# Moving the second output projection's weight-residual splits to GpSimd, and re-gating ScalarE's tile squares

A Trainium2 kernel in raw Bass, reviewed for correctness before it was run.

## The reference

~~~python
import jax, jax.numpy as jnp
from jax import lax
import numpy as np
D_MODEL = 1024
BATCH = 1
SEQ = 512
DEPTH = 2
DEC_BATCH = 8
DEC_SEQ = 4
PAST_LEN = 2048
PAGE_SIZE = 128
N_MIXERS = 2
N_LRU_LAYERS = (DEPTH + 1) // 2
N_SWA_LAYERS = DEPTH // 2
D_RNN = D_MODEL
LRU_BLOCKS = 8
LRU_BLOCK = D_RNN // LRU_BLOCKS
CONV_W = 4
LRU_C = 8.0
N_HEADS = 16
HEAD_DIM = 64
N_KV_HEADS = 2
GROUP = N_HEADS // N_KV_HEADS
WINDOW = 128
BLK = WINDOW
QKV_DIM = (N_HEADS + 2 * N_KV_HEADS) * HEAD_DIM
D_FF = 4 * D_MODEL
ALPHA = (2.0 * DEPTH) ** 0.25
BETA = (8.0 * DEPTH) ** -0.25
LN_EPS = 1e-5
kernel_name = 'hybrid_rglru_swa_sink_decoder_step'
def layer_norm(x, g, b):
    xf = x.astype(jnp.float32)
    mu = jnp.mean(xf, axis=-1, keepdims=True)
    var = jnp.mean(jnp.square(xf - mu), axis=-1, keepdims=True)
    return ((xf - mu) * lax.rsqrt(var + LN_EPS) * g.astype(jnp.float32) + b.astype(jnp.float32)).astype(x.dtype)
def squared_relu_mlp(x, w_up, w_down):
    return jnp.square(jax.nn.relu(x @ w_up)) @ w_down
def recurrent_mixer(x, h0, conv_buf, w_x, b_x, w_y, b_y, conv_w, conv_b,
                    w_ga, b_ga, w_gi, b_gi, lam, w_out, b_out):
    B, T, _ = x.shape
    y = jax.nn.gelu(x @ w_y + b_y, approximate=True)
    u = x @ w_x + b_x
    upad = jnp.concatenate([conv_buf.astype(u.dtype), u], axis=1)
    xc = conv_b + sum(conv_w[k] * upad[:, k:k + T] for k in range(CONV_W))
    new_buf = upad[:, T:]
    xb = xc.reshape(B, T, LRU_BLOCKS, LRU_BLOCK)
    r = jax.nn.sigmoid(jnp.einsum('btni,nij->btnj', xb, w_ga) + b_ga).reshape(B, T, D_RNN)
    gi = jax.nn.sigmoid(jnp.einsum('btni,nij->btnj', xb, w_gi) + b_gi).reshape(B, T, D_RNN)
    log_a = -LRU_C * r.astype(jnp.float32) * jax.nn.softplus(-lam.astype(jnp.float32))
    a = jnp.exp(log_a)
    mult = jnp.sqrt(-jnp.expm1(2.0 * log_a))
    bterm = mult * (gi * xc).astype(jnp.float32)
    bterm = bterm.at[:, 0].add(a[:, 0] * h0.astype(jnp.float32))
    def combine(left, right):
        a1, b1 = left
        a2, b2 = right
        return a1 * a2, a2 * b1 + b2
    _, h = lax.associative_scan(combine, (a, bterm), axis=1)
    out = (h.astype(x.dtype) * y) @ w_out + b_out
    return out, h[:, -1].astype(x.dtype), new_buf
def split_qkv(x, w_qkv, b_qkv):
    B, T, _ = x.shape
    qkv = x @ w_qkv + b_qkv
    nq = N_HEADS * HEAD_DIM
    nk = N_KV_HEADS * HEAD_DIM
    q = qkv[..., :nq].reshape(B, T, N_KV_HEADS, GROUP, HEAD_DIM) * (HEAD_DIM ** -0.5)
    k = qkv[..., nq:nq + nk].reshape(B, T, N_KV_HEADS, HEAD_DIM)
    v = qkv[..., nq + nk:].reshape(B, T, N_KV_HEADS, HEAD_DIM)
    return q, k, v
def softmax_with_sink(scores, mask, sink):
    s = jnp.where(mask, scores, -jnp.inf)
    m = jnp.maximum(jnp.max(s, axis=-1, keepdims=True), sink)
    p = jnp.exp(s - m)
    return p / (jnp.sum(p, axis=-1, keepdims=True) + jnp.exp(sink - m))
def swa_prompt(x, w_qkv, b_qkv, sinks, w_o, b_o):
    B, S, _ = x.shape
    NB = S // BLK
    q, k, v = split_qkv(x, w_qkv, b_qkv)
    qb = q.reshape(B, NB, BLK, N_KV_HEADS, GROUP, HEAD_DIM)
    kb = k.reshape(B, NB, BLK, N_KV_HEADS, HEAD_DIM)
    vb = v.reshape(B, NB, BLK, N_KV_HEADS, HEAD_DIM)
    def band(t):
        prev = jnp.concatenate([jnp.zeros_like(t[:, :1]), t[:, :-1]], axis=1)
        return jnp.concatenate([prev, t], axis=2)
    kband, vband = band(kb), band(vb)
    scores = jnp.einsum('bnqkgd,bnskd->bnkgqs', qb, kband).astype(jnp.float32)
    blk0 = jnp.arange(NB)[:, None] * BLK
    qpos = blk0 + jnp.arange(BLK)[None, :]
    kpos = blk0 - BLK + jnp.arange(2 * BLK)[None, :]
    diff = qpos[:, :, None] - kpos[:, None, :]
    mask = (diff >= 0) & (diff < WINDOW) & (kpos[:, None, :] >= 0)
    sink = sinks.astype(jnp.float32).reshape(N_KV_HEADS, GROUP)[None, None, :, :, None, None]
    probs = softmax_with_sink(scores, mask[None, :, None, None], sink)
    o = jnp.einsum('bnkgqs,bnskd->bnqkgd', probs.astype(v.dtype), vband)
    out = o.reshape(B, S, N_HEADS * HEAD_DIM) @ w_o + b_o
    keep = min(WINDOW, S)
    return out, k[:, S - keep:], v[:, S - keep:]
def swa_sample(x, cache_k, cache_v, w_qkv, b_qkv, sinks, w_o, b_o):
    B, T, _ = x.shape
    w_buf = cache_k.shape[1]
    q, k, v = split_qkv(x, w_qkv, b_qkv)
    k_all = jnp.concatenate([cache_k.astype(k.dtype), k], axis=1)
    v_all = jnp.concatenate([cache_v.astype(v.dtype), v], axis=1)
    scores = jnp.einsum('bqkgd,bskd->bkgqs', q, k_all).astype(jnp.float32)
    qpos = PAST_LEN + jnp.arange(T)
    kpos = jnp.concatenate([PAST_LEN - w_buf + jnp.arange(w_buf), PAST_LEN + jnp.arange(T)])
    diff = qpos[:, None] - kpos[None, :]
    mask = (diff >= 0) & (diff < WINDOW)
    sink = sinks.astype(jnp.float32).reshape(N_KV_HEADS, GROUP)[None, :, :, None, None]
    probs = softmax_with_sink(scores, mask, sink)
    o = jnp.einsum('bkgqs,bskd->bqkgd', probs.astype(v.dtype), v_all)
    out = o.reshape(B, T, N_HEADS * HEAD_DIM) @ w_o + b_o
    return out, k_all[:, T:], v_all[:, T:]
def setup_inputs(seed: int = 0) -> dict:
    key = jax.random.key(seed)
    ks = iter(jax.random.split(key, 40))
    nrm = lambda shape, scale: jax.random.normal(next(ks), shape, jnp.float32) * scale
    w_buf = min(WINDOW, PAST_LEN)
    a0 = jax.random.uniform(next(ks), (N_LRU_LAYERS, D_RNN), jnp.float32, minval=0.9, maxval=0.999)
    return {
        'x_prompt': nrm((BATCH, SEQ, D_MODEL), 1.0),
        'x_sample': nrm((DEC_BATCH, DEC_SEQ, D_MODEL), 1.0),
        'state_lru_h': nrm((N_LRU_LAYERS, DEC_BATCH, D_RNN), 0.5),
        'state_lru_conv': nrm((N_LRU_LAYERS, DEC_BATCH, CONV_W - 1, D_RNN), 1.0),
        'cache_swa_k': nrm((N_SWA_LAYERS, DEC_BATCH, w_buf, N_KV_HEADS, HEAD_DIM), 1.0),
        'cache_swa_v': nrm((N_SWA_LAYERS, DEC_BATCH, w_buf, N_KV_HEADS, HEAD_DIM), 1.0),
        'lru_w_x': nrm((N_LRU_LAYERS, D_MODEL, D_RNN), D_MODEL ** -0.5),
        'lru_b_x': nrm((N_LRU_LAYERS, D_RNN), 0.01),
        'lru_w_y': nrm((N_LRU_LAYERS, D_MODEL, D_RNN), D_MODEL ** -0.5),
        'lru_b_y': nrm((N_LRU_LAYERS, D_RNN), 0.01),
        'lru_conv_w': nrm((N_LRU_LAYERS, CONV_W, D_RNN), CONV_W ** -0.5),
        'lru_conv_b': nrm((N_LRU_LAYERS, D_RNN), 0.01),
        'lru_w_ga': nrm((N_LRU_LAYERS, LRU_BLOCKS, LRU_BLOCK, LRU_BLOCK), LRU_BLOCK ** -0.5),
        'lru_b_ga': nrm((N_LRU_LAYERS, LRU_BLOCKS, LRU_BLOCK), 0.01),
        'lru_w_gi': nrm((N_LRU_LAYERS, LRU_BLOCKS, LRU_BLOCK, LRU_BLOCK), LRU_BLOCK ** -0.5),
        'lru_b_gi': nrm((N_LRU_LAYERS, LRU_BLOCKS, LRU_BLOCK), 0.01),
        'lru_lam': jnp.log(a0) - jnp.log1p(-a0),
        'lru_w_out': nrm((N_LRU_LAYERS, D_RNN, D_MODEL), BETA * D_RNN ** -0.5),
        'lru_b_out': nrm((N_LRU_LAYERS, D_MODEL), 0.01),
        'swa_w_qkv': nrm((N_SWA_LAYERS, D_MODEL, QKV_DIM), D_MODEL ** -0.5),
        'swa_b_qkv': nrm((N_SWA_LAYERS, QKV_DIM), 0.02),
        'swa_sinks': nrm((N_SWA_LAYERS, N_HEADS), 1.0),
        'swa_w_o': nrm((N_SWA_LAYERS, N_HEADS * HEAD_DIM, D_MODEL), BETA * (N_HEADS * HEAD_DIM) ** -0.5),
        'swa_b_o': nrm((N_SWA_LAYERS, D_MODEL), 0.01),
        'mlp_w_up': nrm((DEPTH, D_MODEL, D_FF), D_MODEL ** -0.5),
        'mlp_w_down': nrm((DEPTH, D_FF, D_MODEL), BETA * D_FF ** -0.5),
        'ln1_g': 1.0 + nrm((DEPTH, D_MODEL), 0.01),
        'ln1_b': nrm((DEPTH, D_MODEL), 0.01),
        'ln2_g': 1.0 + nrm((DEPTH, D_MODEL), 0.01),
        'ln2_b': nrm((DEPTH, D_MODEL), 0.01),
    }
def reference(x_prompt, x_sample, state_lru_h, state_lru_conv, cache_swa_k, cache_swa_v,
              lru_w_x, lru_b_x, lru_w_y, lru_b_y, lru_conv_w, lru_conv_b,
              lru_w_ga, lru_b_ga, lru_w_gi, lru_b_gi, lru_lam, lru_w_out, lru_b_out,
              swa_w_qkv, swa_b_qkv, swa_sinks, swa_w_o, swa_b_o,
              mlp_w_up, mlp_w_down, ln1_g, ln1_b, ln2_g, ln2_b):
    xp, xs = x_prompt, x_sample
    h_p, conv_p, k_p, v_p = [], [], [], []
    h_s, conv_s, k_s, v_s = [], [], [], []
    for i in range(DEPTH):
        j = i // N_MIXERS
        if i % N_MIXERS == 0:
            params = (lru_w_x[j], lru_b_x[j], lru_w_y[j], lru_b_y[j], lru_conv_w[j], lru_conv_b[j],
                      lru_w_ga[j], lru_b_ga[j], lru_w_gi[j], lru_b_gi[j], lru_lam[j],
                      lru_w_out[j], lru_b_out[j])
            h0 = jnp.zeros((xp.shape[0], D_RNN), xp.dtype)
            buf0 = jnp.zeros((xp.shape[0], CONV_W - 1, D_RNN), xp.dtype)
            mp, hp, cp = recurrent_mixer(xp, h0, buf0, *params)
            ms, hs, cs = recurrent_mixer(xs, state_lru_h[j], state_lru_conv[j], *params)
            h_p.append(hp); conv_p.append(cp); h_s.append(hs); conv_s.append(cs)
        else:
            params = (swa_w_qkv[j], swa_b_qkv[j], swa_sinks[j], swa_w_o[j], swa_b_o[j])
            mp, kp, vp = swa_prompt(xp, *params)
            ms, ks_, vs_ = swa_sample(xs, cache_swa_k[j], cache_swa_v[j], *params)
            k_p.append(kp); v_p.append(vp); k_s.append(ks_); v_s.append(vs_)
        xp = layer_norm(ALPHA * xp + mp, ln1_g[i], ln1_b[i])
        xs = layer_norm(ALPHA * xs + ms, ln1_g[i], ln1_b[i])
        xp = layer_norm(ALPHA * xp + squared_relu_mlp(xp, mlp_w_up[i], mlp_w_down[i]), ln2_g[i], ln2_b[i])
        xs = layer_norm(ALPHA * xs + squared_relu_mlp(xs, mlp_w_up[i], mlp_w_down[i]), ln2_g[i], ln2_b[i])
    return (xp, xs,
            jnp.stack(h_p), jnp.stack(conv_p), jnp.stack(k_p), jnp.stack(v_p),
            jnp.stack(h_s), jnp.stack(conv_s), jnp.stack(k_s), jnp.stack(v_s))
_drawn_inputs = setup_inputs
def setup_inputs(seed=0):
    import zlib
    import numpy as np
    out = dict(_drawn_inputs(seed))
    spreads = {}
    factors = {'lru_b_y': 21.574,
     'lru_b_ga': 24.629,
     'lru_b_gi': 8.0,
     'lru_b_out': 7.281,
     'swa_sinks': 47.957,
     'swa_b_o': 29.162,
     'ln1_g': 3.982,
     'ln1_b': 10.005,
     'ln2_g': 3.832,
     'ln2_b': 11.801,
     'swa_b_qkv': 8.0}
    for name, (base, spread) in spreads.items():
        noise = np.random.default_rng([zlib.crc32(name.encode()), seed]).standard_normal(out[name].shape)
        drawn = base * np.exp(spread * noise) if base else spread * noise
        out[name] = __import__('jax').numpy.asarray(drawn.astype(out[name].dtype))
    for name, factor in factors.items():
        out[name] = (out[name] * factor).astype(out[name].dtype)
    return out
~~~

## The kernel before

This version passed the check below.

Parts that the change does not touch are left out, as marked.

~~~python
import numpy as np
import concourse.bass as bass
from concourse import mybir
from contextlib import ExitStack
F32 = mybir.dt.float32
F32R = mybir.dt.float32r
ALU = mybir.AluOpType
ACT = mybir.ActivationFunctionType
AX = mybir.AxisListType
D = 1024
SEQ, DEC_B, DEC_T = 512, 8, 4
NS = DEC_B * DEC_T
TOK = SEQ + NS
KT = D // 128
DFF = 4 * D
CHUNKS = DFF // 512
WIN = 128
NB = SEQ // WIN
NKV, GRP, HD = 2, 8, 64
CONV = 4
ALPHA = float(4.0 ** 0.25)
EPS = 1e-5
GELU_IN = 1.0 / 0.044715
GELU_OUT = 0.044715 * float(np.sqrt(2.0 / np.pi))
NEG = -1.0e30
HALF = [(0, 256), (256, TOK - 256)]
HW = TOK - 256
VEC = {}
# ... lines 29 to 35 left out
NVEC = _at
# ... lines 37 to 40 left out
BESIDE = [(2,), (3, 4), (5, 6), (7,)]
STAGES = 4
SLOTS = 8
BANKS = 8
def build(nc, xp_t, xs_t, vec, w_y, w_x, w_ga, w_gi, w_out, w_qkv, w_o, w_up, w_down,
          ck_t, cache_k, cache_v, y_t, small, k_p, v_p, k_s, v_s):
    ctx = ExitStack()
    with ctx:
# ... lines 49 to 114 left out
        bank = ctx.enter_context(nc.psum_tensor("bank", [128, BANKS, 512], F32))
        def sem(name):
            return ctx.enter_context(nc.semaphore(name))
# ... lines 118 to 171 left out
        def plan_mlp(l):
# ... lines 173 to 175 left out
            plan_tiles("down", 2 * l + 1)
        def unit_of(name, L, h, m):
            return mark[(name, L, h, 0 if m < 2 else 2)] + (m if m < 2 else m - 2)
        plan_tiles("o", 0)
# ... lines 180 to 187 left out
        plan(("ln", 3, 1), "AV")
        def read_by(n, who):
            return sum(1 for r in reader[:n] if r == who)
        yv, xv, ov, qv, pv = (w.rearrange("(k p) c -> p k c", p=128) for w in (w_y, w_x, w_out, w_qkv, w_o))
# ... lines 192 to 252 left out
        def _(sp):
            def load(j, src, i=None, per=0):
                if i is None:
                    if j >= STAGES:
                        sp.wait_ge(s_wlo, j - STAGES + 1)
                else:
                    sp.wait_ge(s_wlo, i * per + (j - STAGES + 1))
                n = int(np.prod(src.shape[1:]))
                dst = stage[:, j % STAGES, 0:n]
# ... lines 262 to 292 left out
            for p in range(4):
# ... lines 294 to 300 left out
                j = job_at[("gates", p)][0]
                sp.wait_ge(s_wlo, j - STAGES + 1)
                dst = stage[:, j % STAGES, 0:512].rearrange("p (b g c) -> p b g c", b=2, g=2)
                for n, w in enumerate((w_ga, w_gi)):
# ... lines 305 to 323 left out
        for j, (kind, _) in enumerate(jobs):
            count[j % STAGES] += 32 if kind == "g" else 16
            arrivals.append(count[j % STAGES])
        def split_targets(j):
            kind, w = jobs[j]
            if kind == "g":
# ... lines 330 to 333 left out
        def _(act):
            A = nc.scalar.activation
# ... lines 336 to 340 left out
            def split(js, i=None, per=0, per_units=0, freed=0):
                for j in js:
                    hi, _, raw = split_targets(j)
                    kind, w = jobs[j]
                    if i is None:
                        act.wait_ge(s_arrived[j % STAGES], arrivals[j])
                        if kind == "w" and w >= SLOTS:
                            act.wait_ge(s_unit, free_at[w - SLOTS])
                        if kind == "g" and j >= 14:
                            act.wait_ge(s_unit, mark[("gate", 2 * ((j - 4) // 5) - 3)] + 4)
                    else:
                        act.wait_ge(s_arrived[j % STAGES], i * (16 * per // STAGES) + arrivals[j])
                        act.wait_ge(s_unit, i * per_units + freed)
                    A(hi, raw, ACT.Copy).then_inc(s_whi, 1)
            def unit(n):
                act.wait_ge(s_unit, n + 1)
# ... lines 357 to 376 left out
            def chain(s):
# ... lines 378 to 381 left out
                for t in range(2):
# ... lines 383 to 385 left out
                    A(th_g[:, t, :n], unit(m0 + 2 * t + 1)[:, :n], ACT.Tanh, bias=dv[:, 1, m:m + 1], scale=0.5)\
                        .then_inc(s_evA, 1)
                act.wait_ge(s_evA, read_by(m0 + 4, "A"))
                for t in range(2):
                    m = 2 * p + t
# ... lines 391 to 414 left out
            def gelu_in(s, t):
# ... lines 416 to 418 left out
                if t:
                    act.wait_ge(s_evA, read_by(mark[("y", s)] + 2, "A"))
                    if s >= 1:
                        act.wait_ge(s_gy, s)
                    A(sq[:, :, :n], z[:, s % 2, :, :n], ACT.Square).then_inc(s_gsq, 1)
            def gelu_tanh(s):
                _, n = HALF[s % 2]
                act.wait_ge(s_gin, s + 1)
                A(sq[:, :, :n], sq[:, :, :n], ACT.Tanh, scale=GELU_OUT).then_inc(s_gth, 1)
            for s in range(8):
                _, n = HALF[s % 2]
                act.wait_ge(s_halo, s + 1)
                copy_u(s, 0)
                if s:
                    split(next_jobs(s)[:1])
                copy_u(s, 1)
                if s == 0:
                    x_split(1)
                    split([4])
                    split(next_jobs(s)[:1])
                    act.wait_ge(s_sp, 1)
                    A(tiny[:, 2, :], tiny[:, 1, :], ACT.Exp, scale=-1.0).then_inc(s_spe, 1)
                if s == 1:
                    act.wait_ge(s_dv, 1)
                if s >= 1:
                    gelu_tanh(s - 1)
                if s >= 2:
                    chain_hi(s - 2)
                if s >= 1:
                    last = chain(s - 1)
                act.wait_ge(s_conv, s + 1)
                if s >= 1:
                    act.wait_ge(s_unit, mark[("gate", s - 1)] + 4)
                A(xc_hi[:, :, :n], xc[s % 2][:, :, :n], ACT.Copy).then_inc(s_xchi, 1)
                if s >= 2:
                    act.wait_ge(s_plo, s - 1)
                gelu_in(s, 0)
                if s >= 1:
                    chain_root(s - 1, last)
                gelu_in(s, 1)
                split(next_jobs(s)[1:])
            chain_hi(6)
            split(range(job_at[("o", 0, 1)][0], job_at[("o", 0, 1)][0] + 4))
            gelu_tanh(7)
            chain_root(7, chain(7))
            chain_hi(7)
            def square(L, h, m):
                c0, n = HALF[h]
                pos = tile_pos(L, h, m)
                act.wait_ge(s_s1, pos + 1)
                if pos >= 2:
                    act.wait_ge(s_s2, pos - 1)
                A(sqt[:, pos % 2, :n], acc[:, m, c0:c0 + n], ACT.Square).then_inc(s_sqt, 1)
            def norm_stats(L, h):
                _, n = HALF[h]
                m0 = mark[("ln", L, h)]
                idx = 2 * L + h
                if idx:
                    act.wait_ge(s_xhat, 4 * idx)
                A(mean[:, :n], unit(m0)[:, :n], ACT.Copy).then_inc(s_evA, 1)
                act.wait_ge(s_var, idx + 1)
                A(rstd[:, :n], msq[:, :n], ACT.Sqrt).then_inc(s_std, 1)
            def norm_apply(L, h, beside=lambda t: None):
                c0, n = HALF[h]
                idx = 2 * L + h
                for k in range(KT):
                    act.wait_ge(s_xhat, 4 * idx + k // 2 + 1)
                    g, b = V("ln_g", L * KT + k), V("ln_b", L * KT + k)
                    xhat = acc[:, k, c0:c0 + n]
                    if L < 3:
                        A(x_hi[:, k, c0:c0 + n], xhat, ACT.Identity, bias=b, scale=g).then_inc(s_yhi, 1)
                        if 8 * idx + k >= 2:
                            act.wait_ge(s_ylo, 8 * idx + k - 1)
                        A(y_tmp[:, k % 2, :n], xhat, ACT.Identity, bias=b, scale=g).then_inc(s_y, 1)
                    elif k % 2 == 0:
                        A(xhat, xhat, ACT.Identity, bias=b, scale=g).then_inc(s_yout[0], 1)
                    if k % 2:
                        beside(k // 2)
            def tiles(L, early, late):
                def beside(t):
                    for m in BESIDE[t]:
                        square(L, 1, m)
                    split(late[t:t + 1])
                for m in range(KT):
                    split(early[m:m + 1])
                    square(L, 0, m)
                square(L, 1, 0)
                square(L, 1, 1)
                norm_stats(L, 0)
                norm_apply(L, 0, beside)
            def up(l, q, c=0, i=0):
                c0, n = HALF[q // 4]
                n0 = mark[("up", l)] + 24 * c + q
                t0 = (CHUNKS * l + c) * 8 + q
                act.wait_ge(s_unit, i * 24 + (n0 + 1))
                act.wait_ge(s_hsq, i * 8 + (t0 + 1))
                A(relu[:, q % 2, :n], bank[:, n0 % BANKS, :n], ACT.Relu).then_inc(s_evA, 1)
                act.wait_ge(s_evA, i * 8 + read_by(n0 + 1, "A"))
                A(m_hi[:, q % 4, c0:c0 + n], relu[:, q % 2, :n], ACT.Square).then_inc(s_hhi, 1)
            def mlp(l):
                j0 = job_at[("mlp", l)][0]
                split(range(j0 + 4, j0 + 6))
                norm_stats(2 * l, 1)
# ... lines 522 to 536 left out
            def qkv(g, h, ts=range(4)):
                c0, n = HALF[h]
                for t in ts:
# ... lines 540 to 544 left out
                    else:
# ... lines 546 to 549 left out
                        A(q_tile(i - 2)[:, c0:c0 + 256], src[:, 0:256], ACT.Identity, bias=bq, scale=HD ** -0.5)\
                            .then_inc(s_evA, 1)
            qj = [job_at[("qkv", g)][0] for g in range(3)]
            split(range(qj[1], qj[1] + 2))
            norm_stats(1, 1)
# ... lines 555 to 567 left out
            A(kv_new[:, :, :], bank[0:NS, score_bank(1) + 1, 128:384].rearrange("p (n d) -> p n d", n=2), ACT.Copy)\
                .then_inc(s_tokc, 1)
            oj = job_at[("o", 1, 0)][0]
            def exponentials(T):
                w = step_width(T)
# ... lines 573 to 579 left out
            qkv(2, 1, range(2))
            for it in range(17 + 2):
                if it + 1 < 17:
                    exponentials(it + 1)
                if it < 17:
                    act.wait_ge(s_pt, it + 1)
                    if it >= 2:
                        act.wait_ge(s_pv, it - 1)
                    ins = A(probs_t[:, it % 2, 0, :], bank[:, trans_bank(0), :], ACT.Copy)
                    if step_width(it) > WIN:
                        ordered(ins)
                        rows = NS if it == 16 else 128
                        ins = A(probs_t[0:rows, it % 2, 1, :], bank[0:rows, trans_bank(1), :], ACT.Copy)
                    ins.then_inc(s_pt_read, 1)
                if it >= 2:
                    act.wait_ge(s_pv, it - 1)
                    dst, src = mixed(it - 2, x_hi)
                    A(dst, src, ACT.Copy).then_inc(s_ohi, 1)
                if it % 2 == 0 and it < 16:
# ... lines 599 to 604 left out
        def _(dve):
# ... lines 606 to 611 left out
            def split(js, i=None, per=0):
                for j in js:
                    hi, lo, raw = split_targets(j)
                    dve.wait_ge(s_whi, j + 1 if i is None else i * per + (j + 1))
                    vt.tensor_tensor(lo, raw, hi.bitcast(F32), ALU.subtract).then_inc(s_wlo, 1)
            def unit(n):
                dve.wait_ge(s_unit, n + 1)
                return bank[:, n % BANKS, :]
            def x_split(h, ks=range(4)):
                c0, n = HALF[h]
                for k in ks:
                    dve.wait_ge(s_xhi, 4 * h + k + 1)
                    vt.tensor_tensor(x_lo[:, 2 * k:2 * k + 2, c0:c0 + n], acc[:, 2 * k:2 * k + 2, c0:c0 + n],
                                     x_hi[:, 2 * k:2 * k + 2, c0:c0 + n].bitcast(F32), ALU.subtract).then_inc(s_xlo, 1)
            vt.memset(ones[:, :], 1.0 / D).then_inc(s_const, 1)
            vt.memset(zeros[:, :], 0.0).then_inc(s_const, 1)
# ... lines 628 to 677 left out
            def gated(s):
                _, n = HALF[s % 2]
                dve.wait_ge(s_evA, read_by(mark[("gate", s)] + 4, "A"))
                vt.scalar_tensor_tensor(th_g[:, :, :n], th_g[:, :, :n], 1.0, xc[s % 2][:, :, :n], ALU.add, ALU.mult)\
                    .then_inc(s_gated, 1)
# ... lines 683 to 774 left out
            def tile_done(L, h, m, src, n_read):
                c0, n = HALF[h]
                if n_read > 8:
                    dve.wait_ge(s_evV, n_read - 8)
                vt.tensor_tensor(acc[:, m, c0:c0 + n], src[:, :n], acc[:, m, c0:c0 + n], ALU.add)\
                    .then_inc(s_evV, 1)
                pos = tile_pos(L, h, m)
                dve.wait_ge(s_evV, n_read)
                if pos:
                    dve.wait_ge(s_s1, pos)
                s1 = sums[h][0]
                vt.tensor_tensor(s1[:, :n], acc[:, m, c0:c0 + n], zeros[:, :n] if m == 0 else s1[:, :n], ALU.add)\
                    .then_inc(s_s1, 1)
            def norm_stats(L, h):
                _, n = HALF[h]
                m0 = mark[("ln", L, h)]
                idx = 2 * L + h
                dve.wait_ge(s_evA, read_by(m0 + 1, "A"))
                ordered(vt.tensor_tensor(msq[:, :n], mean[:, :n], mean[:, :n], ALU.mult))
                vt.tensor_tensor(msq[:, :n], unit(m0 + 1)[:, :n], msq[:, :n], ALU.subtract).then_inc(s_evV, 1)
                dve.wait_ge(s_evV, read_by(m0 + 2, "V"))
                vt.tensor_scalar(msq[:, :n], msq[:, :n], 0.0, EPS, ALU.max, ALU.add).then_inc(s_var, 1)
            def norm_apply(L, h, beside=lambda t: None):
# ... lines 798 to 803 left out
                def low(k):
# ... lines 805 to 807 left out
                    vt.tensor_tensor(x_lo[:, k, c0:c0 + n], y_tmp[:, k % 2, :n],
                                     x_hi[:, k, c0:c0 + n].bitcast(F32), ALU.subtract).then_inc(s_ylo, 1)
                for t in range(2):
                    seq[0] += 1
                    vt.tensor_tensor(pair(acc, t), pair(acc, t), wide(mean), ALU.subtract).then_inc(s_seqV, 1)
                dve.wait_ge(s_std, idx + 1)
                ordered(vt.reciprocal(rstd[:, :n], rstd[:, :n]))
# ... lines 815 to 824 left out
            def add_tile(name, L, h, m):
                n0 = unit_of(name, L, h, m)
                tile_done(L, h, m, unit(n0), read_by(n0 + 1, "V"))
            def tiles(name, L, early, late):
                def beside(t):
# ... lines 830 to 842 left out
            def up(l, q, c=0, i=0):
                c0, n = HALF[q // 4]
                n0 = mark[("up", l)] + 24 * c + q
                t0 = (CHUNKS * l + c) * 8 + q
                dve.wait_ge(s_evA, i * 8 + read_by(n0 + 1, "A"))
                dve.wait_ge(s_hlo, i * 8 + (t0 + 1))
                vt.tensor_tensor(h_sq[:, q % 2, :n], relu[:, q % 2, :n], relu[:, q % 2, :n], ALU.mult)\
# ... lines 850 to 852 left out
                vt.tensor_tensor(m_lo[:, q % 4, c0:c0 + n], h_sq[:, q % 2, :n],
                                 m_hi[:, q % 4, c0:c0 + n].bitcast(F32), ALU.subtract).then_inc(s_hlo, 1)
            def mlp(l):
                j0 = job_at[("mlp", l)][0]
                split(range(j0 + 4, j0 + 6))
                norm_stats(2 * l, 1)
# ... lines 859 to 866 left out
                with dve.Fori(0, CHUNKS - 1) as i:
                    for q in range(16):
# ... lines 869 to 872 left out
                        dve.wait_ge(s_unit, i * 24 + (n0 + 1))
                        dve.wait_ge(s_evV, i * 16 + (read_by(n0, "V") - 8))
                        vt.tensor_tensor(acc[:, q % 8, c0:c0 + n], bank[:, n0 % BANKS, :n],
                                         acc[:, q % 8, c0:c0 + n], ALU.add).then_inc(s_evV, 1)
                    for q in range(8):
                        if q % 2 == 0:
                            split([j0 + 12 + q // 2], i, 8)
                        up(l, q, 1, i)
                tiles("down", 2 * l + 1, next_slabs(("qkv", 0)) if l == 0 else (), ())
            dve.wait_ge(s_res0, 2)
            tiles("o", 0, (), next_slabs(("mlp", 0)))
            mlp(0)
            qj = job_at[("qkv", 1)][0]
            split(range(qj, qj + 2))
            norm_stats(1, 1)
            norm_apply(1, 1, lambda t: split(range(qj + 1 + t, qj + 2 + t)) if t in (1, 2) else None)
            split(range(qj + 4, qj + 6))
            oj = job_at[("o", 1, 0)][0]
            def mask_max(T):
                w = step_width(T)
# ... lines 893 to 898 left out
                if T < 16:
                    mk = V("mask", 2 * WIN - w, w).rearrange("p (o c) -> p o c", o=1).broadcast_to([128, 4, w])
                    vt.tensor_tensor(pr, src, mk, ALU.add).then_inc(s_sm, 1)
                else:
                    mk = V("mask_rows", 0, 2 * w).rearrange("p (b c) -> p b c", b=2)
                    for v in range(2):
                        ins = vt.tensor_tensor(pr[:, 2 * v:2 * v + 2, :], src[:, 2 * v:2 * v + 2, :], mk, ALU.add)
                        if v == 0:
                            seq[0] += 1
                            ins.then_inc(s_seqV, 1)
                    ins.then_inc(s_sm, 1)
                sink = V("sinks", 4 * (T % 4), 4) if T < 16 else V("sink_rows", 0, 4)
                dve.wait_ge(s_sm, T + 1)
                ordered(vt.tensor_reduce(st[:, 0, :], pr, AX.X, ALU.max))
                ordered(vt.tensor_tensor(st[:, 0, :], st[:, 0, :], sink, ALU.max))
                seq[0] += 1
                vt.tensor_tensor(st[:, 3, :], sink, st[:, 0, :], ALU.subtract).then_inc(s_seqV, 1)
                vt.tensor_scalar(st[:, 1, :], st[:, 0, :], -1.0, None, ALU.mult).then_inc(s_max, 1)
            def denominators(T):
                st = stat[:, T % 2]
                dve.wait_ge(s_exp, T + 1)
                ordered(vt.tensor_tensor(st[:, 5, :], st[:, 2, :], st[:, 4, :], ALU.add))
                ordered(vt.reciprocal(st[:, 6, :], st[:, 5, :]))
                if T >= 2:
                    dve.wait_ge(s_pt, T - 1)
                for e in range(4):
                    ins = vt.tensor_scalar(scale_by[:, T % 2, e, :], V("ident", 0, 128), st[:, 6, e:e + 1], None,
                                           ALU.mult)
                    if e < 3:
                        seq[0] += 1
                        ins.then_inc(s_seqV, 1)
                ins.then_inc(s_diag, 1)
            mask_max(0)
            mask_max(1)
            denominators(0)
            for it in range(17 + 2):
                if it + 2 < 17:
                    mask_max(it + 2)
                if it + 1 < 17:
                    denominators(it + 1)
                if it >= 2:
                    dve.wait_ge(s_ohi, it - 1)
                    dst, src = mixed(it - 2, x_lo)
                    hi, _ = mixed(it - 2, x_hi)
                    vt.tensor_tensor(dst, src, hi.bitcast(F32), ALU.subtract).then_inc(s_olo, 1)
                if it % 2 == 0 and it < 16:
                    split([oj + it // 2])
            dve.wait_ge(s_res, 8 * 4)
            tiles("o", 2, (), next_slabs(("mlp", 1)))
            mlp(1)
            norm_stats(3, 1)
            norm_apply(3, 1)
        @block.gpsimd
        def _(pool):
            pt = nc.gpsimd
            seq = [0]
            pool.wait_ge(s_vec, 16)
            def residual0(h):
                c0, n = HALF[h]
                for k in range(KT):
                    pool.wait_ge(s_xlo, 4 * h + k // 2 + 1)
                    ins = pt.tensor_scalar(acc[:, k, c0:c0 + n], acc[:, k, c0:c0 + n], ALPHA, V("b_out", k),
                                           ALU.mult, ALU.add)
                    if k < KT - 1:
                        ins.then_inc(s_seqP, 1)
                ins.then_inc(s_res0, 1)
            residual0(0)
            def low_product(s):
                p, (c0, n) = s // 2, HALF[s % 2]
                pool.wait_ge(s_phi, s + 1)
                pt.tensor_tensor(m_lo[:, 2 * p:2 * p + 2, c0:c0 + n], z[:, s % 2, :, :n],
                                 m_hi[:, 2 * p:2 * p + 2, c0:c0 + n].bitcast(F32), ALU.subtract).then_inc(s_plo, 1)
            for s in range(8):
                p, h = s // 2, s % 2
                c0, n = HALF[h]
                pool.wait_ge(s_evA, read_by(mark[("x", s)] + 2, "A"))
                if s >= 2:
                    pool.wait_ge(s_gated, s - 1)
                    pool.wait_ge(s_xclo, s - 1)
                xcs = xc[s % 2]
                for t in range(2):
                    m = 2 * p + t
                    ins = pt.tensor_scalar(xcs[:, t, 0:256], u[:, t, 0:256], V("conv_w", m), V("conv_b", m),
                                           ALU.mult, ALU.add)
                    if h == 1:
                        ins.then_inc(s_seqP, 1)
                        ins = pt.tensor_scalar(xcs[:, t, 256:n].rearrange("p (b t) -> p b t", t=DEC_T),
                                               us[:, t, :, 0:DEC_T], V("conv_w", m), V("conv_b", m),
                                               ALU.mult, ALU.add)
                    if t == 0:
                        ins.then_inc(s_seqP, 1)
                ins.then_inc(s_conv0, 1)
                if s >= 2:
                    low_product(s - 2)
                pool.wait_ge(s_xchi, s + 1)
                if s:
                    pool.wait_ge(s_unit, mark[("gate", s - 1)] + 4)
                pt.tensor_tensor(xc_lo[:, :, :n], xcs[:, :, :n], xc_hi[:, :, :n].bitcast(F32), ALU.subtract)\
                  .then_inc(s_xclo, 1)
                if s == 0:
# ... lines 999 to 1001 left out
            def add_square(L, h, m):
                _, n = HALF[h]
                pos = tile_pos(L, h, m)
                s2 = sums[h][1]
                pool.wait_ge(s_sqt, pos + 1)
                if pos:
                    pool.wait_ge(s_s2, pos)
                pt.tensor_tensor(s2[:, :n], sqt[:, pos % 2, :n], zeros[:, :n] if m == 0 else s2[:, :n], ALU.add)\
                  .then_inc(s_s2, 1)
            def centre(L, h):
                c0, n = HALF[h]
                pool.wait_ge(s_evA, read_by(mark[("ln", L, h)] + 1, "A"))
                for t in (2, 3):
                    pair = acc[:, 2 * t:2 * t + 2, c0:c0 + n]
                    wide = mean[:, 0:n].rearrange("p (o n) -> p o n", o=1).broadcast_to([128, 2, n])
                    pt.tensor_tensor(pair, pair, wide, ALU.subtract).then_inc(s_cent, 1)
            def residual(L, h):
                c0, n = HALF[h]
                idx = 2 * L + h
                for k in range(KT):
                    a = acc[:, k, c0:c0 + n]
                    if L < 3:
                        pool.wait_ge(s_y, 8 * idx + k + 1)
                        pt.tensor_scalar(a, a, dv[:, 5 + L, k:k + 1], dv[:, 8 + L, k:k + 1], ALU.mult, ALU.add)\
                          .then_inc(s_res, 1)
                    elif k % 2:
                        pool.wait_ge(s_xhat, 4 * idx + k // 2 + 1)
                        pt.tensor_scalar(a, a, V("ln_g", L * KT + k), V("ln_b", L * KT + k), ALU.mult, ALU.add)\
                          .then_inc(s_yout[1], 1)
            def tiles(L):
                for pos in range(2 * KT):
                    if pos == KT + 2:
                        centre(L, 0)
                    add_square(L, pos // KT, pos % KT)
            def after_tiles(L):
                centre(L, 1)
                residual(L, 0)
                residual(L, 1)
            def mlp(l):
                after_tiles(2 * l)
                tiles(2 * l + 1)
                after_tiles(2 * l + 1)
            tiles(0)
            pool.dma_start(kc_t[:, :, :], ck_t).then_inc(s_cache, 16)
            pool.dma_start(vc[:, :, :], cache_v.rearrange("b s c -> s b c")).then_inc(s_cache, 16)
            pool.dma_start(k_s[:, 0:WIN - DEC_T, :], cache_k[:, DEC_T:WIN, :]).then_inc(s_kept, 16)
            pool.dma_start(v_s[:, 0:WIN - DEC_T, :], cache_v[:, DEC_T:WIN, :]).then_inc(s_kept, 16)
            pool.dma_start(small, out_small[:, :, :]).then_inc(s_kept, 16)
            mlp(0)
            pool.wait_ge(s_tokc, 3)
            pool.dma_start(k_p, k_tok[:, :]).then_inc(s_kept, 16)
            pool.dma_start(v_p, v_tok[:, NB - 1, :]).then_inc(s_kept, 16)
            for n, dst in ((0, k_s), (1, v_s)):
                for b in range(DEC_B):
                    pool.dma_start(dst[b, WIN - DEC_T:WIN, :], kv_new[DEC_T * b:DEC_T * b + DEC_T, n, :])\
                        .then_inc(s_kept, 16)
            tiles(2)
            mlp(1)
        @block.tensor
        def _(pe):
            mm = nc.tensor.matmul
            def free_bank(n):
                prev = n - BANKS
                if prev >= floor[0]:
                    who = reader[prev]
                    pe.wait_ge(s_evA if who == "A" else s_evV, read_by(prev + 1, who))
            floor = [0]
            def product(n, width, pieces):
                out = bank[:, n % BANKS, :width]
                last = len(pieces) - 1
                for k, (wh, wl, xh, xl) in enumerate(pieces):
                    mm(out, wh, xh, start=(k == 0), stop=False)
                    mm(out, wh, xl, start=False, stop=False)
                    ins = mm(out, wl, xh, start=False, stop=(k == last))
                ins.then_inc(s_unit, 1)
            def slab(w0, k, off):
                s = (w0 + k) % SLOTS
                return w_hi[:, s, off:off + 128], w_lo[:, s, off:off + 128]
            def act_cols(hi, lo, k, h):
                c0, n = HALF[h]
                return hi[:, k, c0:c0 + n], lo[:, k, c0:c0 + n]
            def pair_unit(n, w0, t, h):
                free_bank(n)
                product(n, HALF[h][1], [(*slab(w0, k // 4, 256 * (k % 4) + 128 * t), *act_cols(x_hi, x_lo, k, h))
                                        for k in range(KT)])
            def quad_pieces(w0, t, h, hi=x_hi, lo=x_lo):
                return [(*slab(w0, k // 2, 512 * (k % 2) + 128 * t), *act_cols(hi, lo, k, h)) for k in range(KT)]
            def down_pieces(w0, m, h):
                return [(*slab(w0, k, 128 * m), *act_cols(m_hi, m_lo, k, h)) for k in range(4)]
            def gates(s):
                p, h = s // 2, s % 2
                n = HALF[h][1]
                pe.wait_ge(s_wlo, job_at[("gates", p)][0] + 1)
                pe.wait_ge(s_xclo, s + 1)
                for t in range(2):
                    for g in range(2):
                        n0 = mark[("gate", s)] + 2 * t + g
                        free_bank(n0)
                        off = 256 * t + 128 * g
                        product(n0, n, [(gate_hi[:, p % 2, off:off + 128], gate_lo[:, p % 2, off:off + 128],
                                         xc_hi[:, t, :n], xc_lo[:, t, :n])])
            def norm_sums(L, h):
                _, n = HALF[h]
                n0 = mark[("ln", L, h)]
                pe.wait_ge(s_s1, tile_pos(L, h, 7) + 1)
                free_bank(n0)
                mm(bank[:, n0 % BANKS, :n], ones[:, :], sums[h][0][:, :n], start=True, stop=True).then_inc(s_unit, 1)
# ... lines 1109 to 1112 left out
            def group_by_k(ns, h, pieces_of, ready, middle=None):
# ... lines 1114 to 1116 left out
                for k in range(KT):
                    for on in ready(k):
                        pe.wait_ge(*on)
                    for t, n in enumerate(ns):
# ... lines 1121 to 1125 left out
                        if k == KT - 1:
                            ins.then_inc(s_unit, 1)
                    if k == 2 and middle:
                        middle()
            pe.wait_ge(s_const, 2)
            for s in range(8):
                p, h = s // 2, s % 2
                j, w0 = job_at[("pair", p)]
                if s == 0:
                    def pieces0(t):
                        return [(*slab(w0, k // 4, 256 * (k % 4) + 128 * t), *act_cols(x_hi, x_lo, k, 0))
                                for k in range(KT)]
                    group_by_k(range(2), 0, pieces0,
                               lambda k: ((s_xlo, k // 2 + 1), (s_wlo, k // 4 + 1)))
                else:
                    if s == 1:
                        pe.wait_ge(s_xlo, 8)
                    pe.wait_ge(s_wlo, j + 2)
                    for t in range(2):
                        pair_unit(mark[("x", s)] + t, w0, t, h)
                if s:
                    gates(s - 1)
                pe.wait_ge(s_wlo, j + 4)
                for t in range(2):
                    pair_unit(mark[("y", s)] + t, w0 + 2, t, h)
            gates(7)
            def project(l, between={}):
                L = 2 * l
                src = (m_hi, m_lo) if l == 0 else (x_hi, x_lo)
                for h in range(2):
                    for m in range(KT):
                        j, w0 = job_at[("o", l, m // 4)]
                        if l == 0 and h == 0 and m < 4:
                            if m == 0:
                                pe.wait_ge(s_wlo, j + 4)
                                n0 = unit_of("o", L, 0, 0)
                                group_by_k(range(n0, n0 + 4), 0, lambda t: quad_pieces(w0, t, 0, *src),
                                           lambda k: ((s_plo, (1, 3, 5, 7)[k // 2]),))
                            continue
                        if h == 0 and m % 4 == 0:
                            pe.wait_ge(s_wlo, j + 4)
                        if (h, m) == (1, 2):
                            norm_sums(L, 0)
                        if l == 0 and m == 0 and h == 1:
                            pe.wait_ge(s_plo, 8)
                        if l == 1 and h == 0 and m in (0, 4, 6):
                            pe.wait_ge(*((s_sm, 17) if m == 0 else (s_pt_read, 17) if m == 4 else (s_olo, 17)))
                        n0 = unit_of("o", L, h, m)
                        free_bank(n0)
                        pieces = quad_pieces(w0, m % 4, h, *src)
                        product(n0, HALF[h][1], pieces)
                        if h == 0 and m in between:
                            between[m]()
            def mlp(l):
                j0, w0 = job_at[("mlp", l)]
                u0, loop0 = mark[("up", l)], mark[("loop", l)]
                v0, a0 = read_by(loop0, "V"), read_by(loop0, "A")
                t0 = 8 * CHUNKS * l
                idx = 4 * l
                for h in range(2):
                    group_by_k(range(u0 + 4 * h, u0 + 4 * h + 4), h, lambda t: quad_pieces(w0, t, h),
                               lambda k: ((s_wlo, j0 + k // 2 + 1), (s_ylo, 8 * (idx + h) + k + 1)),
                               (lambda: norm_sums(2 * l, 1)) if h == 0 else None)
                with pe.Fori(0, CHUNKS - 1) as i:
                    pe.wait_ge(s_wlo, i * 8 + (j0 + 8))
                    for q in range(16):
                        h, m = q // 8, q % 8
# ... lines 1193 to 1196 left out
                        else:
                            pe.wait_ge(s_evV, i * 16 + (v0 + q - 7))
                        product(loop0 + q, HALF[h][1], down_pieces(w0 + 4, m, h))
                    pe.wait_ge(s_wlo, i * 8 + (j0 + 12))
                    for q in range(8):
                        pe.wait_ge(s_evV, i * 16 + (v0 + q + 9))
                        product(loop0 + 16 + q, HALF[q // 4][1], quad_pieces(w0, q % 4, q // 4))
                L = 2 * l + 1
                pe.wait_ge(s_wlo, j0 + 8 * CHUNKS)
                for h in range(2):
                    pe.wait_ge(s_hlo, t0 + 8 * (CHUNKS - 1) + 4 * h + 6)
# ... lines 1208 to 1272 left out
            def qkv(g, h, only=None):
                j, w0 = job_at[("qkv", g)]
                nu = 4 if g < 2 else 2
                if h == 0 and not only:
                    pe.wait_ge(s_wlo, j + nu)
                n0 = mark[("qkv", g, h)]
                if g == 0:
# ... lines 1280 to 1294 left out
            qkv(2, 0, 0)
            pe.wait_ge(s_evA, read_by(mark[("qkv", 2, 0)], "A"))
            pe.wait_ge(s_evV, read_by(mark[("qkv", 2, 0)], "V"))
            scores(0)
            for n in range(NB):
# ... lines 1300 to 1309 left out
            scores(2)
            pe.wait_ge(s_evA, read_by(mark["attention"], "A"))
            for T in range(16):
                transposes(T)
# ... lines 1314 to 1325 left out
def kernel(x_prompt, x_sample, state_lru_h, state_lru_conv, cache_swa_k, cache_swa_v,
# ... lines 1327 to 1381 left out
    args = [nc.dram_tensor(k, v.shape, mybir.dt.from_np(v.dtype), kind="ExternalInput").ap()
            for k, v in arrays.items()]
    args += [nc.dram_tensor(k, s, F32, kind="ExternalOutput").ap() for k, s in outs.items()]
# ... lines 1385 to 1396 left out
~~~

## The change

The VectorE attention loop also computed the low halves of the eight output-projection weight slabs. That work moves to GpSimd, which is free between its key/value stores and the next layer-norm tiles, and VectorE rejoins the `s_wlo` count after attention. Separately, ScalarE's square of a finished residual tile now starts when the tile's accumulation into `acc` is done, without waiting for the running-sum add that follows. Both changes shorten chains through VectorE and leave the arithmetic alone.

~~~diff
--- before.py
+++ after.py
@@ -464,9 +464,9 @@
             chain_hi(7)
             def square(L, h, m):
                 c0, n = HALF[h]
                 pos = tile_pos(L, h, m)
-                act.wait_ge(s_s1, pos + 1)
+                act.wait_ge(s_evV, read_by(unit_of("down" if L % 2 else "o", L, h, m) + 1, "V"))
                 if pos >= 2:
                     act.wait_ge(s_s2, pos - 1)
                 A(sqt[:, pos % 2, :n], acc[:, m, c0:c0 + n], ACT.Square).then_inc(s_sqt, 1)
             def norm_stats(L, h):
@@ -940,10 +940,9 @@
                     dve.wait_ge(s_ohi, it - 1)
                     dst, src = mixed(it - 2, x_lo)
                     hi, _ = mixed(it - 2, x_hi)
                     vt.tensor_tensor(dst, src, hi.bitcast(F32), ALU.subtract).then_inc(s_olo, 1)
-                if it % 2 == 0 and it < 16:
-                    split([oj + it // 2])
+            dve.wait_ge(s_wlo, oj + 8)
             dve.wait_ge(s_res, 8 * 4)
             tiles("o", 2, (), next_slabs(("mlp", 1)))
             mlp(1)
             norm_stats(3, 1)
@@ -1054,8 +1053,13 @@
             for n, dst in ((0, k_s), (1, v_s)):
                 for b in range(DEC_B):
                     pool.dma_start(dst[b, WIN - DEC_T:WIN, :], kv_new[DEC_T * b:DEC_T * b + DEC_T, n, :])\
                         .then_inc(s_kept, 16)
+            pool.wait_ge(s_wlo, job_at[("o", 1, 0)][0])
+            for j in range(job_at[("o", 1, 0)][0], job_at[("o", 1, 0)][0] + 8):
+                hi, lo, raw = split_targets(j)
+                pool.wait_ge(s_whi, j + 1)
+                pt.tensor_tensor(lo, raw, hi.bitcast(F32), ALU.subtract).then_inc(s_wlo, 1)
             tiles(2)
             mlp(1)
         @block.tensor
         def _(pe):
~~~

## The check

The check is the build for the chip, then a run in the instruction-level simulator with its race detector on. The run must end, and the outputs must be finite and agree with the reference within bounds. The ways it can end:

A. it passes
B. a data race: two accesses to the same memory (SBUF, PSUM or DRAM) that nothing orders, a PSUM bank conflict among them
C. a semaphore race: a wait that different increments can meet, or an increment or clear that is not ordered with a wait and can change what the wait sees
D. deadlock or hang: instructions wait on each other for ever, whether the build finds the cycle, the simulator stops, or the run times out
E. NaN or inf turns up in an output or on the way
F. wrong values: finite, but they differ from the reference by more than the check allows
G. a read of memory that was never written or still holds another tile's data, or an access out of bounds
H. the build refuses the kernel: no space, an operand or instruction that the hardware rules do not allow, or a check of the builder such as low-precision accumulation
I. the chip stops the program with an error

## The review, before the run

**Count on `s_wlo`, now fed by two engines (least trusted).**
- VectorE's last splits before attention are `qj..qj+1`, then `qj+2` and `qj+3` beside `norm_apply(1, 1)`, then `split(range(qj + 4, qj + 6))`. The QKV groups take 4, 4 and 2 jobs, so `oj = qj + 6` and the semaphore rests at exactly `oj`.
- GpSimd first runs `pool.wait_ge(s_wlo, job_at[("o", 1, 0)][0])`, so its eight increments follow all of VectorE's.
- VectorE's next increment, in `tiles("o", 2, ...)` or later, follows `dve.wait_ge(s_wlo, oj + 8)`.
- All increments therefore form one chain. SP's `j - STAGES + 1` and PE's `j + 4` waits each have a single meaning. The old loop covered `oj + 0..7`, and so does the new one.

**Stage and slab buffers.**
- GpSimd waits `s_whi >= j + 1`. ScalarE raised that after waiting for the slab's arrival and, before overwriting a slot, for `s_unit >= free_at[w - SLOTS]`. PE is therefore done with the old `w_lo` slot.
- SP refills a stage slot only after `s_wlo >= j - 3`, which now implies the GpSimd read has completed.
- PE reads `w_lo` only after `s_wlo >= j + 4`. Later VectorE writes to the slots follow PE's reads through `s_unit`, then `s_whi`.

**Deadlock.**
- GpSimd reaches the loop after `mlp(0)` and `s_tokc >= 3`. The third `s_tokc` increment, from the `kv_new` copy, precedes ScalarE's attention loop.
- Slab `oj + 4` needs `s_wlo >= oj + 1`, which needs only `s_whi >= oj + 1`, ScalarE's first slab of this group.
- Nothing inside attention waits for `tiles(2)` on GpSimd, and VectorE's `s_res` wait is for residuals already issued before the new loop. No cycle.

**Ordering VectorE loses inside attention.**
- The old split also made VectorE wait on ScalarE every second trip. The visible dependences have their own waits: `s_exp` for `stat`, `s_pt >= T - 1` for `scale_by`, `s_ohi` for the mixed output.
- `mask_max(it + 2)` follows `denominators(it)`, so the two-slot `stat` buffer is safe.
- The probability-buffer waits are not shown. A split on even trips only could not have protected every trip, so an explicit wait is very likely. This is the main remaining doubt.
- PE's first half of the projection needs `x_lo` for steps 0..7. `s_sm >= 17` comes from trip 14, after the mixed steps up to 11. It never depended on the splits.

**ScalarE's `square` on `s_evV`.**
- `tile_done` raises `s_evV` on the very add that writes `acc[:, m, c0:c0 + n]`, and itself waits for the same `read_by(n0 + 1, "V")`. `"down" if L % 2 else "o"` picks the right unit names: o for 0 and 2, down for 1 and 3.
- VectorE's order is eight tiles of half 0, two of half 1, the norm's V read, then six tiles. That matches the unit order, with `norm_sums(L, 0)` at `(1, 2)`. Units of the MLP loop are numbered over all trips, as PE's bank waits also require.
- Only VectorE increments `s_evV`.
- ScalarE and VectorE now may read `acc` together, which is harmless. The next writers, `centre` and VectorE's subtract, follow `s_evA` from the mean. That follows PE's norm matmul, which waits `s_s1` for the half's last tile. So VectorE's sum reads are still covered without ScalarE's old wait.
- Reuse of `sqt` keeps its `s_s2` wait. Reuse of the square sums still reaches back to PE's old read, because VectorE's add comes after its `norm_stats` wait.

**Operands and numerics.** The operands are SBUF only; the Trainium skill's GPSIMD Engine Reference forbids PSUM there. GpSimd already does the same subtraction with `hi.bitcast(F32)` for `m_lo` and `xc_lo`. No slab depends on another, so the skill's warning about consecutive Pool instructions on different cores does not apply. `split_targets` is in the enclosing scope, and the results are the same fp32 differences.

A 90%, B 4%, C 2%, D 2%, E 0.3%, F 0.7%, G 0.3%, H 0.6%, I 0.1%.

Forecast: A.

## The result

The version passed the check.

## Which parts matter

Each of these was run through the same check:

- the change without its part at lines 468 to 468 (from `act.wait_ge(s_s1, pos + 1)`) of the kernel before: passed the check
- the change without its part at lines 944 to 945 (from `if it % 2 == 0 and it < 16:`) of the kernel before: failed with a data race ("RaceCondition: Single-core race (core 0) / WRITE(w_lo_50) without proper synchronization with prior op WRITE(w_lo_50) which is DVE instruction #750, but this WRITE is only synchronized with DVE instructions through #738. / Prior Instruction I-3117 : DVE TensorTensor wait:S[slab_hi_done]>=103 out=[dt.float32r@w_lo_50_set+2048:[[8192, 128], [1, 1024]]] in=[dt.float32@stage_51_set+2048:[[4096, 128], [1, 1024]], dt.float32@w_hi_49_set+2048:[[8192, 128], [1, 1024]]] op=AluOpType.subtract  update:S[slab_lo_done]++1")
- the change without its part at lines 1058 to 1058 (from `tiles(2)`) of the kernel before: deadlocked ("DeadlockException: Deadlock detected! / simulate(): machine quiescent with 7 timeline(s) still parked — deadlock: /   core 0 I-1472: parked on SemWait { wait: SyncWait { sync_type: semaphore, id: 108, ant_name: Some("slab_arrived_2"), wait_mode: sem_ge_imm, wait_value: Some(448), wait_reg: None }, receive_overhead_ns: 4 }")

## Why

**Where the numbers start.** Each pair takes four weight jobs and one gate job, which the shown `(j - 4) // 5` fits, so the four pairs use 20. The first output projection takes 8, the first MLP `8 * CHUNKS` = 64, and QKV 4 + 4 + 2. That puts `oj` at 102, and the eight moved slabs are jobs 102 to 109. The tool text of the two failing part runs agrees with this count.

**One count, two engines.** `s_wlo` is now raised by VectorE, then GpSimd, then VectorE. The first hand-over is `pool.wait_ge(s_wlo, job_at[("o", 1, 0)][0])`: GpSimd starts only after VectorE's 102 increments. The second is `dve.wait_ge(s_wlo, oj + 8)`: VectorE adds nothing until 110. Each value therefore has one meaning for SP, PE and VectorE.

SP can load job 102 at a count of 99, while VectorE still owes low halves of earlier jobs. Without the first wait, the order of GpSimd's increments after those would rest on other waits, such as `act.wait_ge(s_pt, it + 1)` in ScalarE's attention loop; were they too weak, GpSimd's increments could satisfy waits meant for the earlier jobs. Likewise job 110 can be loaded at 107. Without the second wait, its count would be kept behind GpSimd's last slabs by other waits, such as PE's `pe.wait_ge(s_wlo, j + 4)` in the projection that VectorE's tiles depend on. Whether those other waits would do was not tested: no run dropped one of the two waits and nothing else.

**One writer per slab.** With VectorE's old split left in, and so without `dve.wait_ge(s_wlo, oj + 8)`, the run failed with a race between two writes of `w_lo_50`. The printed prior write waits for `slab_hi_done` at 103, which is job 102. Its stage offset 2048 is slot 2, and 102 mod 4 is 2. The other write is not named, but GpSimd's subtract for the same slab fits: both engines wait for the same `s_whi` value and nothing orders them against each other. The move therefore needs the VectorE loop removed.

**The increments must come from somewhere.** With GpSimd's loop left out, the run deadlocked. The printed waiter wants `slab_arrived_2` at 448. Stage slot 2 holds one gate job (14), worth 32, so 448 is job 106.

In ScalarE's order, jobs 102 to 105 come before it; their loads need counts of 99 to 102, all available. SP's load of job 106 stands behind `sp.wait_ge(s_wlo, j - STAGES + 1)`, which is 103. VectorE's next increment stands behind its wait for 110. So ScalarE waits for SP, SP for an increment, and no engine can reach one. In the full change GpSimd, past its wait for 102, supplies it once `s_whi` reaches 103.

**Slot reuse.** For a weight slab outside the MLP loop whose slot was used before, ScalarE overwrites the `w_hi` slot after `act.wait_ge(s_unit, free_at[w - SLOTS])`, and GpSimd follows through `pool.wait_ge(s_whi, j + 1)`. That orders its `w_lo` write after PE's old reads.

**The square.** The new wait counts the very add that writes `acc[:, m, c0:c0 + n]`, which carries `.then_inc(s_evV, 1)`. Dropping the `+ 1` would let ScalarE read before that add is done (not run). Later writers of `acc` still follow VectorE's sum reads: PE's `pe.wait_ge(s_s1, tile_pos(L, h, 7) + 1)` precedes the mean, and centring waits for the mean. With this part left out the check also passed, so the move does not rely on it.

**Not settled.** No timing is shown, so whether either part shortens the kernel is open. Several waits inside attention stand in lines left out; for those the passing run alone speaks.

## On a chip

The pass says nothing of speed: the Trainium skill's page on SBUF says a VectorE instruction with two SBUF inputs and a GpSimd instruction that reads SBUF exclude each other on a shared port pair, so the moved subtracts may stall VectorE's attention work or be stalled by it. The code orders the moved slabs by semaphores and not by timing, so such stalls should not change the values; no chip run is shown.

## The review in hindsight

The forecast was right, and the step that decided it was treating `s_wlo` as the place of least trust. The review showed that the semaphore "rests at exactly `oj`" before GpSimd starts, and that VectorE's next increment follows `oj + 8`. Both part runs that failed lie on that hand-over: one broke the single writer, the other removed the increments.

Its deadlock step was also the right one: "Slab `oj + 4` needs `s_wlo >= oj + 1`". The left-out run stuck at exactly that slab, job 106.

One argument was loose. "A split on even trips only could not have protected every trip, so an explicit wait is very likely" is a likelihood about lines not printed, not a proof. The review marked it as its main remaining doubt, which was the proper weight; the pass closed it. The count was also left symbolic, although the job sizes in the code would have given 102 to 109.

## What to carry to other kernels

When work that raises a counted semaphore moves to another engine, check three things together: the old engine no longer does it, the new engine starts only once the old count is complete, and the old engine resumes only after the new one has finished. Here, leaving the old writer in gave a write-write race, and leaving the new one out gave a deadlock at the first load that needed the missing increment. Count the jobs to real numbers, since the semaphore values in a tool message then name the slab.
